# A change to a kernel

A Trainium2 kernel in raw Bass. Each change is traced through the code before it is run; then its result is given, and at the end why.

## The inputs

From the reference program:

~~~python
D_MODEL = 1024
BATCH = 1
SEQ = 128
DEPTH = 2
DEC_BATCH = 1
DEC_SEQ = 512
PAST_LEN = 128
GRID_W = 64
BLOCK = 128
ROPE_BASE = 10000.0
EPS = 1e-6
N_Q_HEADS = 8
N_KV_HEADS = 2
HEAD_DIM = 64
ATT_Q = N_Q_HEADS * HEAD_DIM
ATT_KV = N_KV_HEADS * HEAD_DIM
N_RET_HEADS = 4
RET_DK = 128
RET_DV = 128
RET_W = N_RET_HEADS * RET_DK
N_MLP_GROUPS = 4
MLP_W = 512
MLP_GC = MLP_W // N_MLP_GROUPS
N_BRANCH = 3
IN_COLS = ATT_Q + 2 * ATT_KV + 4 * RET_W + 2 * MLP_W + N_BRANCH * D_MODEL
N_MOD = 6
N_EXPERTS = 16
N_EXPERT_GROUPS = 4
EXPERTS_PER_GROUP = N_EXPERTS // N_EXPERT_GROUPS
TOP_K = 2
EXPERT_FF = 512
MOE_BLOCK = 128
kernel_name = 'hybrid_diffusion_prefix_trunk_step'
~~~

The reference program's inputs, by name, type and shape:

~~~text
x_prompt: float32 [1, 128, 1024]
x_sample: float32 [1, 512, 1024]
cache_k: float32 [1, 2, 128, 2, 64]
cache_v: float32 [1, 2, 128, 2, 64]
state_ret_fwd: float32 [1, 2, 4, 128, 128]
state_ret_bwd: float32 [1, 2, 4, 128, 128]
c: float32 [1, 1024]
c_ctx: float32 [1024]
w_mod: float32 [2, 1024, 6144]
b_mod: float32 [2, 6144]
norm1: float32 [2, 1024]
norm2: float32 [2, 1024]
w_in: float32 [2, 1024, 6912]
q_norm: float32 [2, 64]
k_norm: float32 [2, 64]
ret_decay_fwd: float32 [2, 4]
ret_decay_bwd: float32 [2, 4]
ret_gn: float32 [2, 512]
mlp_norm: float32 [2, 512]
w_spatial: float32 [2, 4, 128, 128]
b_spatial: float32 [2, 4, 128]
w_att_o: float32 [2, 512, 1024]
w_ret_o: float32 [2, 512, 1024]
w_mlp_o: float32 [2, 512, 1024]
w_out: float32 [2, 1024, 1024]
w_router: float32 [1024, 16]
b_router: float32 [16]
w_gate: float32 [2, 16, 1024, 512]
w_up: float32 [2, 16, 1024, 512]
w_down: float32 [2, 16, 512, 1024]
~~~

## The kernel

This version passes the check below. Parts that the changes do not touch are left out, as marked.

~~~python
from contextlib import ExitStack
import numpy as np
import concourse.bass as bass
from concourse import mybir
F32 = mybir.dt.float32
U32 = mybir.dt.uint32
F32R = mybir.dt.float32r
ALU = mybir.AluOpType
ACT = mybir.ActivationFunctionType
AX = mybir.AxisListType
P = 128
D = 1024
KD = D // P
LAYERS = 2
NT = 5
NS = 4
PROMPT = NT - 1
T = NT * P
GRID_W = 64
EPS = 1e-6
HQ, HKV, DH = 8, 2, 64
HR = 4
NMOD = 6
# ... lines 24 to 29 left out
PAIRS = NE // 2
OVER_PAIRS = (NBLK - NE) // 2
# ... lines 32 to 37 stand in the diff
STATES = [(0, 0), (0, 1), (0, 2), (1, 3), (1, 2), (1, 1), (0, PROMPT), (1, PROMPT)]
def rope_table(dim):
    rows = NS * P // GRID_W
    r = np.repeat(np.arange(rows, dtype=np.float32), GRID_W)
    c = np.tile(np.arange(GRID_W, dtype=np.float32), rows)
# ... lines 43 to 49 left out
def shape_tables():
    i = np.arange(P, dtype=np.float32)
    row = np.broadcast_to(i, (P, P))
    col = row.T
    persistent = [np.eye(P), (col < row), np.ones((P, P)), rope_table(DH), rope_table(P),
# ... lines 55 to 65 left out
    def __init__(self, sem, per, before=0):
        self.sem, self.per, self.before = sem, per, before
# ... lines 68 to 71 left out
        self.eng, self.sem, self.n = eng, sem, 0
# ... lines 73 to 80 left out
def trunk(nc, I, O):
    with ExitStack() as ctx:
        def sem(name):
            return ctx.enter_context(nc.semaphore(name))
        def signal(name, per, before=0):
            return Signal(sem(name), per, before)
        def sb(name, cols, dt=F32):
            return ctx.enter_context(nc.sbuf_tensor(name, [P, cols], dt))
        mod_dram = nc.dram_tensor("mod_dram", (LAYERS, 2, NMOD, D), F32, kind="Internal").ap()
# ... lines 90 to 92 left out
        base = -(-nc.sbuf_base // 32) * 32
        ring_lo = sb("ring_lo", 4 * SLOT)
        work = sb("work", 17664)
        hT = sb("hT", KD * T)
        branch = sb("branch", 3 * 4 * T)
# ... lines 98 to 108 left out
        ps = ctx.enter_context(nc.psum_tensor("ps", [P, 8, 512], F32))
        def w_(a, n):
            return work[:, a:a + n]
        slot = [ring_lo[:, s * SLOT:(s + 1) * SLOT] for s in range(4)] + [w_(0, SLOT), w_(SLOT, SLOT)]
# ... lines 113 to 117 left out
        before = take(const, P)
        ones = take(const, P)
# ... lines 120 to 150 left out
        scT = take(small, 16)
# ... lines 152 to 155 left out
        attT = branch[:, 0:4 * T].rearrange("p (c t) -> p c t", c=4)
        retT = branch[:, 4 * T:8 * T].rearrange("p (c t) -> p c t", c=4)
        cmT = branch[:, 8 * T:12 * T].rearrange("p (c t) -> p c t", c=4)
        aux = branch[:, 4 * T:8 * T]
# ... lines 160 to 169 left out
        mod_mm = sem("mod_mm")
        mod_ev = sem("mod_ev")
        mod_st = sem("mod_st")
        zeroed = sem("zeroed")
        y_zero = sem("y_zero")
        cond_in = sem("cond_in")
# ... lines 176 to 206 stand in the diff
        xs_out = signal("xs_out", 16)
        v_step = sem("dve_step")
# ... lines 209 to 224 left out
        hr_g = signal("h_joined", 2)
# ... lines 226 to 240 left out
        at_a = signal("attT_ready", NT)
# ... lines 242 to 310 left out
        def w(eng, sig, l, n):
            eng.wait_ge(sig.sem, sig.at(l, n))
        def w_loop(eng, sig, value):
            eng.wait_ge(sig.sem, value)
            eng.sem_inc(waited, 1)
        def full_at(key):
# ... lines 317 to 323 stand in the diff
                 "out0": (w_p, 2 * NT - 1), "out1": (w_p, 2 * NT)}
            for b in range(3):
                z[f"g{b}0"] = (g_p, 8 * b + 4)
                z[f"g{b}1"] = (g_p, 8 * b + 8)
                z[f"o{b}"] = (o3_p, 8 * b + 8)
            sig, n = z[name]
            return sig.sem, sig.at(l, n)
        block = ctx.enter_context(nc.Block())
        @block.sync
        def _(sp):
            def load(s, src, nk, cols):
                sp.dma_start(slot[s][:, 0:nk * cols].rearrange("p (k c) -> p k c", k=nk), src).then_inc(full[s], 16)
            def rows(ap):
                return ap.rearrange("(k p) c -> p k c", p=P)
            def source(key):
                if key[0] == "mod":
                    return rows(I["w_mod"][key[1], :, key[2] * 512:(key[2] + 1) * 512]), KD, 512
# ... lines 341 to 346 left out
                c0 = {"q": 0, "kv": 512, "qr": C_QR, "kr": C_QR + 512, "vr": C_QR + 1024, "gr": C_QR + 1536,
                      "mu": C_MU, "mv": C_MU + 512}.get(name)
                if c0 is None:
                    c0 = C_GATE + D * int(name[1]) + 512 * int(name[2])
                cols = 256 if name == "kv" else 512
                return rows(I["w_in"][l, :, c0:c0 + cols]), KD, cols
            def expert(l, e, half):
                for i, (nm, nk, cols) in enumerate((("w_gate", KD, FF), ("w_up", KD, FF), ("w_down", 4, D))):
                    src = I[nm][l:l + 1, bass.ds(e, 1)].rearrange("o e (k p) c -> p (o e k) c", p=P)
                    yield 3 * half + i, src, nk, cols
            def read_before(l, n, j, s):
                if s % 3 < 2:
                    w_loop(sp, a_p, a_p.at(l, 2 * (n - 2) + 1 + s % 3) + 4 * j)
                else:
                    w_loop(sp, y_p, y_p.at(l, 2 * (n - 2) + 2) + 4 * j)
            held = [None] * 6
            for key in plan:
                if key[0] != "experts":
# ... lines 365 to 374 stand in the diff
                l = key[1]
                tiles = [tile for half in range(2) for tile in expert(l, half, half)]
                for n in ((4, 5, 0, 1, 3, 2) if l + 1 < LAYERS else (0, 2, 3, 1, 4, 5)):
                    s, src, nk, cols = tiles[n]
                    if s < 4:
                        sp.wait_ge(*last_read(held[s]))
                    elif s == 4:
                        w(sp, h2_p, l, NT)
                        w(sp, h2_out, l, 16 * NT)
                    load(s, src, nk, cols)
                with sp.Fori(1, PAIRS) as j:
# ... lines 386 to 389 left out
                w(sp, y_p, l, 4 * PAIRS)
                n_over = sp.value_load(slots_u[0:1, N_OVER:N_OVER + 1], min_val=0, max_val=9)
# ... lines 392 to 399 left out
                with sp.Else():
                    for s in range(6):
                        sp.sem_inc(full[s], 16 * OVER_PAIRS)
# ... lines 403 to 428 left out
        mixT = w_(8192, KD * T).rearrange("p (k t) -> p k t", k=KD)
# ... lines 430 to 436 left out
        shift2 = [w_(5120, D), branch[:, 5120:6144]]
        gain2 = [w_(6144, D), branch[:, 6144:7168]]
        norm2_row = w_(7168, D)
# ... lines 440 to 446 stand in the diff
        hd = [w_(13312 + 512 * b, 512) for b in range(2)]
        hdT = [w_(14336 + 512 * b, 512) for b in range(2)]
# ... lines 449 to 451 left out
        gate2 = branch[:, 0:2 * D].rearrange("p (s d) -> p s d", s=2)
        zeros = branch[:, 8 * T:8 * T + 512]
        cond_rows = hT[0:16, 0:P]
        at[0] = 8 * T
        (r_sc, r_sel, r_mask, r_oh0, r_oh1, r_oh, r_tmp, r_masked) = (
            take(branch, NT * NE).rearrange("p (t e) -> p t e", t=NT) for _ in range(8))
        r_m1, r_n1, r_m2, r_n2 = (take(branch, NT * NG) for _ in range(4))
        r_gs = take(branch, NT * 8).rearrange("p (t e) -> p t e", t=NT)
        r_top = take(branch, NT * 8).rearrange("p (t e) -> p t e", t=NT)
        r_gi = take(branch, NT * 8).bitcast(U32).rearrange("p (t e) -> p t e", t=NT)
        r_ei = take(branch, NT * 8).bitcast(U32).rearrange("p (t e) -> p t e", t=NT)
        r_gf = take(branch, NT)
# ... lines 464 to 468 left out
        r_hi, r_ob, r_sum, r_fl = (take(branch, NT) for _ in range(4))
        r_cnt, r_ov, r_c0, r_c1, r_ex = (take(branch, NE) for _ in range(5))
        r_le = take(branch, OVER * NE).rearrange("p (b e) -> p b e", b=OVER)
        r_eo = take(branch, OVER)
        r_mod = [take(branch, NT) for _ in range(2)]
        assert at[0] <= 12 * T, at[0]
# ... lines 475 to 478 left out
        def bank(b, n=512):
            return ps[:, b, 0:n]
        def two(b):
            return ps[:, b:b + 2, :].rearrange("p b c -> p (b c)")[:, 0:T]
        def halves(b):
            return ps[:, b:b + 2, 0:T // 2]
        def in_halves(a):
# ... lines 486 to 518 stand in the diff
                    pe.wait_ge(full[s], full_at((l, name)))
# ... lines 520 to 530 stand in the diff
                for g in range(4):
                    i = pe.transpose(ps[:, 5, g * P:(g + 1) * P], ws_raw[:, g * P:(g + 1) * P], ident)
                i.then_inc(au_p.sem, 1)
                def turn_in(tt):
# ... lines 535 to 538 left out
                    for k in range(KD):
                        i = pe.transpose(ps[:, 2 * (tt % 2) + k // 4, (k % 4) * P:(k % 4 + 1) * P],
                                         xn[:, tt, k * P:(k + 1) * P], ident)
                    i.then_inc(tr_p.sem, 1)
                def project(g, name, tt, cols):
                    wt = loaded(name)
# ... lines 545 to 572 left out
                def turn_qk(tt):
# ... lines 574 to 580 left out
                    pe.transpose(ps[:, 2 + tt % 2, 0:P], src, ident).then_inc(qt_p.sem, 1)
# ... lines 582 to 588 left out
                def score(u):
# ... lines 590 to 594 left out
                    part = slice(half * DH, half * DH + DH)
                    if tt < NS:
                        pe.matmul(bank(b), qT[part, i4, tok(tt)], kT[part, 0:512], start=True, stop=True)
                        i = pe.matmul(bank(b + 1, P), qT[part, i4, tok(tt)], kT[part, 512:640], start=True, stop=True)
                    else:
                        i = pe.matmul(bank(b, P), qT[part, i4, tok(tt)], kT[part, 640:768], start=True, stop=True)
                    i.then_inc(s_p.sem, 1)
                def turn_probs(u):
# ... lines 603 to 605 left out
                    nk = 5 if u // HQ < NS else 1
                    for c in range(nk):
                        out = ps[:, 4, c * P:(c + 1) * P] if c < 4 else ps[:, 5, 0:P]
                        i = pe.transpose(out, prob[u % 2][:, c * P:(c + 1) * P], ident)
                    i.then_inc(pt_p.sem, 1)
                def values(u):
                    tt, h = divmod(u, HQ)
                    kv = 640 + DH * (h // 4)
# ... lines 614 to 619 stand in the diff
                            v = zq[:, PROMPT, kv:kv + DH]
                        elif c < NS:
                            v = zq[:, c, kv:kv + DH]
                        else:
                            v = v_cache[:, kv - 640:kv - 640 + DH]
                        i = mm(ps[:, 6 + tt % 2, h * DH:(h + 1) * DH], probT[u % 2][:, c * P:(c + 1) * P], v, c, nk)
                    i.then_inc(pv_p.sem, 1)
                def turn_att(tt):
                    w(pe, at_v, l, tt + 1)
                    for c in range(4):
                        i = pe.transpose(ps[:, 6 + tt % 2, c * P:(c + 1) * P], zq[:, tt, c * P:(c + 1) * P], ident)
                    i.then_inc(at_p.sem, 1)
                NU = NT * HQ
                w(pe, qt_a, l, NT + 1)
                score(0)
                project_split(2, "vr", NT - 1)
                for u in range(NU):
# ... lines 637 to 641 left out
                    if u >= 1:
# ... lines 643 to 648 stand in the diff
                for n, (_, tt) in enumerate(STATES):
# ... lines 650 to 652 left out
                    for h in range(HR):
                        hs = slice(h * P, (h + 1) * P)
                        i = pe.matmul(ps[:, n % 2, hs], kdec[n % 2][:, hs], zr[:, tt, 2, hs], start=True, stop=True)
                    i.then_inc(kv_p.sem, 1)
                def turn_ret(tt):
# ... lines 658 to 660 left out
                    for c in range(4):
                        i = pe.transpose(ps[:, 7, c * P:(c + 1) * P], o_tmp[:, c * P:(c + 1) * P], ident)
                    i.then_inc(rt_p.sem, 1)
                w(pe, pt_a, l, NU)
                w(pe, at_a, l, NT)
                wt = loaded("gr")
# ... lines 667 to 702 left out
                for s, name in enumerate(("mu", "mv")):
                    wt = loaded(name)
# ... lines 705 to 778 left out
                for tt in range(NT):
                    for half in range(2):
                        q = 2 * tt + half
                        wt = loaded(f"out{half}")
                        if q >= 4:
                            w(pe, x_v, l, q - 3)
                        for k in range(KD):
                            i = mm(bank(q % 4), mixT[:, k, tok(tt)], wt[:, k * 512:(k + 1) * 512], k, KD)
# ... lines 787 to 793 left out
                for tt in range(NT):
# ... lines 795 to 807 stand in the diff
                    for t2 in range(tt):
                        mm(out, ones, r_oh[:, t2, :], t2, tt + 1)
                    mm(out, before, r_oh[:, tt, :], tt, tt + 1)
# ... lines 811 to 823 stand in the diff
                    pe.wait_ge(xb_in[b].sem, xb_in[b].at(l, 16 * ((n - b) // 2 + 1)) + (16 * j if on else 0))
                    if n >= 1:
                        pe.wait_ge(xt_a.sem, xt_a.at(l, n) + (2 * j if on else 0))
                    for c in range(KD):
                        i = pe.transpose(ps[:, c // 4, (c % 4) * P:(c % 4 + 1) * P],
                                         xb[b][:, c * P:(c + 1) * P], ident)
                    i.then_inc(xt_p.sem, 1)
                def pair(j, n0, u0):
                    def got(s):
                        pe.wait_ge(full[s], 16 * j + 16 * (expert_base[l][s] + u0 + 1))
                        return slot[s]
                    def gate(b):
                        pe.wait_ge(xt_a.sem, xt_a.at(l, n0 + b + 1) + 2 * j)
                        pe.wait_ge(y_a.sem, y_a.at(l, 2 * (n0 + b) - 2) + 4 * j)
                        wt = got(3 * b)
                        for k in range(KD):
                            i = mm(bank(2 + b), xbT[b][:, k * P:(k + 1) * P], wt[:, k * 512:(k + 1) * 512], k, KD)
                        i.then_inc(a_p.sem, 1)
                    def up(b):
                        wt = got(3 * b + 1)
# ... lines 844 to 851 left out
                    def down(b):
                        pe.wait_ge(ht_v.sem, ht_v.at(l, n0 + b + 1) + 2 * j)
                        wt = got(3 * b + 2)
# ... lines 855 to 885 left out
        def _(act):
            A = act.activation
            for n, nm in enumerate(("c", "c_ctx")):
                src = I[nm].rearrange("o (k p) -> (o k) p", p=P) if nm == "c" else I[nm].rearrange("(k p) -> k p", p=P)
                act.dma_start(cond_rows[KD * n:KD * n + KD, :], src).then_inc(cond_in, 16)
            act.dma_start(const[:, :], I["persistent"]).then_inc(cond_in, 16)
# ... lines 892 to 895 left out
            A(scT, ps[:, 7, 0:16], ACT.Silu).then_inc(cond_s, 1)
            step = Steps(act, a_step)
            roots = [0]
            def root(l, ap):
# ... lines 900 to 919 stand in the diff
                    c0 = 16 * cond_of(tt)
                    for k in range(4):
                        i = A(h3[:, k, tok(tt)], ps[:, 2 * (tt % 2), k * P:(k + 1) * P], ACT.Identity,
                              bias=modc[:, c0 + k:c0 + k + 1], scale=modc[:, c0 + KD + k:c0 + KD + k + 1])
                    i.then_inc(h_a.sem, 1)
                def take_z(g):
# ... lines 926 to 935 left out
                    A(dst, bank(4 + g % 4, n), ACT.Copy, scale=(float(P) ** -0.5 if retention_k else 1.0)
                      ).then_inc(z_a.sem, 1)
# ... lines 938 to 944 stand in the diff
                    take_z(2 * tt)
# ... lines 946 to 949 left out
                step.do(A(lg, lg, ACT.Exp))
                step.do(A(lg, lg, ACT.Copy, scale=-1.0))
                for f in range(2):
                    for h in range(HR):
                        s_ = lg[:, 4 * f + h:4 * f + h + 1]
                        A(dec_q[:, f, h, :], dist[:, (4 + f) * P:(5 + f) * P], ACT.Exp, scale=s_)
                        A(dec_tmp[:, f, h, :], dist[:, 2 * f * P:(2 * f + 1) * P], ACT.Exp, scale=s_)
                    A(dec_k[:, 4 * f:4 * f + 4], lg[:, 4 * f:4 * f + 4], ACT.Exp, scale=kpos[:, f:f + 1])
                A(dec_chunk, lg, ACT.Exp, scale=float(P)).then_inc(dec_a.sem, 1)
# ... lines 959 to 962 left out
                def take_qk(tt):
# ... lines 964 to 967 left out
                    A(kT[:, k0:k0 + P], bank(2 + tt % 2, P), ACT.Copy).then_inc(qt_a.sem, 1)
# ... lines 969 to 972 left out
                def exp_unit(u):
                    n = 640 if u // HQ < NS else P
                    w(act, mx_v, l, u + 1)
                    A(prob[u % 2][:, 0:n], two(2 * (u % 2))[:, 0:n], ACT.Exp, bias=negmax[:, u:u + 1],
                      accum_out=psums[:, u:u + 1]).then_inc(e_a.sem, 1)
                def take_att(tt):
                    w(act, at_p, l, tt + 1)
                    w(act, hr_g, l, 2)
                    A(attT[:, :, tok(tt)], heads(bank(6 + tt % 2)), ACT.Copy).then_inc(at_a.sem, 1)
                NU = NT * HQ
                exp_unit(0)
                take_z(5 * NT - 1)
                for u in range(NU):
# ... lines 986 to 988 left out
                    n = 640 if u // HQ < NS else P
# ... lines 990 to 995 stand in the diff
                def take_ret(tt):
                    w(act, rt_p, l, tt + 1)
                    A(retT[:, :, tok(tt)], heads(bank(7)), ACT.Copy).then_inc(rt_ev.sem, 1)
                for tt in range(NT):
# ... lines 1000 to 1002 left out
                    A(flat(rkT), bank(3), ACT.Copy).then_inc(rk_a.sem, 1)
# ... lines 1004 to 1006 left out
                    A(sgr, bank(5), ACT.Silu).then_inc(gr_a.sem, 1)
# ... lines 1008 to 1012 left out
                for g in range(2 * NT):
                    w(act, m_p, l, g + 1)
                    A((gu if g < NT else gv)[:, g % NT, :], bank(g % 4), ACT.Gelu_apprx_tanh).then_inc(m_a.sem, 1)
                root(l, st[:, 0:NT])
                act.wait_ge(y_zero, 32)
                for tt in range(NT):
                    w(act, cm_p, l, tt + 1)
                    A(cmT[:, :, tok(tt)], heads(bank(6 + tt % 2)), ACT.Copy).then_inc(cm_a.sem, 1)
                for n in range(24):
# ... lines 1022 to 1024 left out
                    A(in_halves(sg[n % 2]), halves(2 * (n % 2)), ACT.Sigmoid).then_inc(g_a.sem, 1)
                def take_h2(tt):
                    w(act, h2_p, l, tt + 1)
                    A(h2T[:, 0:4, tok(tt)], heads(bank(4 + 2 * (tt % 2))), ACT.Copy).then_inc(h2_a.sem, 1)
                for tt in range(NT):
# ... lines 1030 to 1032 left out
                    A(sq2, xh[:, tt, :], ACT.Square, accum_out=st[:, tt:tt + 1]).then_inc(ssq2.sem, 1)
                    root(l, st[:, tt:tt + 1])
                    if tt >= 1:
                        take_h2(tt - 1)
                take_h2(NT - 1)
# ... lines 1038 to 1045 stand in the diff
                        act.wait_ge(xt_p.sem, xt_p.at(l, n + 1) + 2 * j)
                        A(xbT[b], ps[:, 0:2, :].rearrange("p b c -> p (b c)"), ACT.Copy).then_inc(xt_a.sem, 1)
                    def gate(b):
                        act.wait_ge(a_p.sem, a_p.at(l, 2 * (n0 + b) + 1) + 4 * j)
                        A(sa[b], bank(2 + b), ACT.Silu).then_inc(si_a.sem, 1)
                    def store(b):
                        act.wait_ge(y_out[b].sem, y_out[b].at(l, 16 * (n0 // 2)) + 16 * j)
                        for half in range(2):
                            act.wait_ge(y_p.sem, y_p.at(l, 2 * (n0 + b) + half + 1) + 4 * j)
                            A(yb[b][:, half * 512:half * 512 + 512], bank(2 + b if half else 7),
                              ACT.Copy).then_inc(y_a.sem, 1)
# ... lines 1057 to 1062 left out
                    take_x(0, n0 + 2)
                    store(1)
# ... lines 1065 to 1071 stand in the diff
                for b in range(2):
                    w(act, y_out[b], l, 16 * PAIRS)
# ... lines 1074 to 1084 left out
                def weigh(tt):
                    w(act, y1_in[tt % 2], l, 16 * (tt // 2 + 1))
                    A(y1[tt % 2], y1[tt % 2], ACT.Copy, scale=r_wn[0][:, tt:tt + 1]).then_inc(w0_a.sem, 1)
                weigh(0)
                for tt in range(NT):
# ... lines 1090 to 1097 stand in the diff
                        square_in(tt)
                        root(l + 1, st[:, tt:tt + 1])
        @block.vector
        def _(dve):
# ... lines 1102 to 1118 left out
            for l in range(LAYERS):
# ... lines 1120 to 1128 left out
                def modulate(tt):
                    w(V, tr_p, l, tt + 1)
                    c0 = 16 * cond_of(tt)
                    for k in range(4, KD):
                        i = TS(out=h3[:, k, tok(tt)], in0=ps[:, 2 * (tt % 2) + 1, (k - 4) * P:(k - 3) * P],
# ... lines 1134 to 1145 left out
                    i.then_inc(hs_v.sem, 1)
                def split_z(name):
# ... lines 1148 to 1154 stand in the diff
                    V.tensor_copy(high, slot[s_]).then_inc(zh_v.sem, 1)
                modulate(0)
                modulate(1)
                split_z("qr")
# ... lines 1159 to 1167 left out
                split_z("kr")
# ... lines 1169 to 1267 left out
                def split_gate(n):
                    br, c = divmod(n, KD)
                    name = f"g{br}{c // 4}"
                    V.wait_ge(full[slot_of[l, name]], full_at((l, name)))
# ... lines 1272 to 1431 left out
                w(V, tk_p, l, 1)
                V.tensor_copy(slots_u[:, 0:NTAB], ps[:, 2, 0:NTAB]).then_inc(tk_v.sem, 1)
# ... lines 1434 to 1440 stand in the diff
                        V.wait_ge(a_p.sem, a_p.at(l, 2 * (n0 + b) + 2) + 4 * j)
                        TT(out=hd[b], in0=sa[b], in1=bank(4 + b), op=ALU.mult).then_inc(hd_v.sem, 1)
# ... lines 1443 to 1457 left out
                for tt in range(NT):
# ... lines 1459 to 1465 left out
                    if l + 1 < LAYERS and tt >= 1:
                        norm_in(l + 1, tt - 1)
                if l + 1 < LAYERS:
                    norm_in(l + 1, NT - 1)
                    w(V, cb_v, l, NT)
# ... lines 1471 to 1486 stand in the diff
                G.dma_start(mod_rows[32:40, :], I["norm1"][l].rearrange("(k p) -> k p", p=P)).then_inc(aux_in.sem, 16)
                for out, nm in ((qk_gain[:, 0:DH], "q_norm"), (qk_gain[:, DH:2 * DH], "k_norm"),
                                (ret_gain, "ret_gn"), (mlp_gain, "mlp_norm"), (lg[:, 0:4], "ret_decay_fwd"),
                                (lg[:, 4:8], "ret_decay_bwd")):
                    spread(out, I[nm][l]).then_inc(aux_in.sem, 16)
                G.dma_start(ws_raw.rearrange("p (g j) -> p g j", g=4),
                            I["w_spatial"][l].rearrange("g i j -> i g j")).then_inc(aux_in.sem, 16)
                with nc.allow_non_contiguous_dma(reason="512 numbers, once per layer"):
                    G.dma_start(bs, I["b_spatial"][l].rearrange("g i -> i g")).then_inc(aux_in.sem, 16)
                G.dma_start(kc_raw, I["cache_k"][:, l].rearrange("b t h d -> (b t) (h d)")).then_inc(aux_in.sem, 16)
                G.dma_start(v_cache, I["cache_v"][:, l].rearrange("b t h d -> (b t) (h d)")).then_inc(aux_in.sem, 16)
                for n, nm in enumerate(("state_ret_fwd", "state_ret_bwd")):
                    G.dma_start(heads(s_raw[:, 512 * n:512 * n + 512]),
                                I[nm][:, l].rearrange("b h d e -> d (b h) e")).then_inc(aux_in.sem, 16)
                G.dma_start(dist, I["distances"]).then_inc(aux_in.sem, 16)
            def first_mod_rows(l):
                for cond in range(2):
                    G.dma_start(mod_rows[2 * KD * cond:2 * KD * cond + 2 * KD, :],
# ... lines 1505 to 1521 stand in the diff
                if l == 0:
# ... lines 1523 to 1526 left out
                for n, name in enumerate(("qr", "kr", "vr")):
                    s_ = slot_of[l, name]
# ... lines 1529 to 1534 stand in the diff
                    G.dma_start(O[nm][:, l].rearrange("b t h d -> (b t) (h d)"),
                                zq[:, PROMPT, 512 + P * n:640 + P * n]).then_inc(kv_out.sem, 16)
                w(G, z_p, l, 5 * NT)
                for n in range(2):
                    part = slice(4 * T * n, 4 * T * (n + 1))
                    G.tensor_tensor(out=hT[:, part], in0=h_high[n].bitcast(F32), in1=h_lo[:, part].bitcast(F32),
                                    op=ALU.add).then_inc(hr_g.sem, 1)
                if l == 0:
                    w(G, hr_g, l, 2)
                    G.memset(zeros, 0.0).then_inc(zeroed, 1)
                    G.wait_ge(zeroed, 1)
# ... lines 1546 to 1551 stand in the diff
                w(G, s_p, l, NT * HQ)
# ... lines 1553 to 1565 left out
                for n in range(2):
                    part = slice(n * 4 * T, (n + 1) * 4 * T)
                    G.tensor_tensor(out=h_lo[:, part], in0=hT[:, part], in1=h_hi[:, part].bitcast(F32),
# ... lines 1569 to 1575 stand in the diff
                w(G, g_p, l, 24)
                spread(shift2[0], mod_row_of(0, 3)).then_inc(mod2_in.sem, 16)
                spread(gain2[0], mod_row_of(0, 4)).then_inc(mod2_in.sem, 16)
                spread(norm2_row, I["norm2"][l]).then_inc(mod2_in.sem, 16)
# ... lines 1580 to 1583 left out
                for tt in range(NT):
                    w(G, h2_v, l, tt + 1)
# ... lines 1586 to 1592 stand in the diff
                if l + 1 < LAYERS:
# ... lines 1594 to 1603 left out
                gather(0, slice(0, 1))
# ... lines 1605 to 1612 stand in the diff
                    for b, n in ((1, n0 + 1), (0, n0 + 2)):
# ... lines 1614 to 1631 left out
                    w(G, xb_in[b], l, xb_in[b].per)
# ... lines 1633 to 1640 stand in the diff
                    if tt >= 2:
                        w(G, cb_v, l, tt - 1)
                    for n, (dst, sig) in enumerate(((y1[b], y1_in[b]), (y2[b], y2_in[b]))):
# ... lines 1644 to 1652 stand in the diff
                        G.dma_start(out, xr[:, tt, :]).then_inc(fin_out, 16)
            G.wait_ge(kv_out.sem, LAYERS * kv_out.per)
            G.wait_ge(st_out.sem, LAYERS * st_out.per)
            G.wait_ge(fin_out, 16 * NT)
_INS = ["x_prompt", "x_sample", "cache_k", "cache_v", "state_ret_fwd", "state_ret_bwd", "c", "c_ctx", "w_mod", "b_mod",
# ... lines 1658 to 1660 left out
_OUTS = [("y_prompt", (1, P, D)), ("y_sample", (1, NS * P, D)), ("new_k", (1, LAYERS, P, HKV, DH)),
         ("new_v", (1, LAYERS, P, HKV, DH)), ("new_sf", (1, LAYERS, HR, P, P)), ("new_sb", (1, LAYERS, HR, P, P))]
def kernel(**inputs):
# ... lines 1664 to 1674 left out
    for key, a in arrays.items():
        ins[key[3:-5]] = nc.dram_tensor(key, a.shape, _mybir.dt.from_np(a.dtype), kind="ExternalInput").ap()
# ... lines 1677 to 1681 left out
~~~

## The check

Each version is built for the chip and then run in the instruction-level simulator with its race detector on. The run must end, and the outputs must be finite and agree with the reference within bounds. A version can fail by a data race, a semaphore race, a deadlock, NaN or inf, wrong values, a read of memory that it has not written, or a refusal by the build. The simulator fills memory that was never written with NaN and refuses most reads of bytes that still belong to an earlier tile. The race detector takes semaphore waits and drains, with what follows from them, as order. Queue order serves between TensorE's matmuls and transposes, except in the row-tile case below; on another engine it does not order a compute instruction's write after an earlier compute instruction's read, whatever the distance. It also counts as data races, when nothing orders them, two engines on one PSUM bank and 32-partition quadrant, reads included; two matmuls from different row tiles of one tiling mode into one bank and quadrant; and two Pool instructions in which different Q7 cores both read or both write the same 16 partitions, the cores being counted from each operand's start partition. A wait on an engine's compute instruction covers its earlier compute instructions. Most reads of SBUF or PSUM bytes last written under another tensor's name are refused, padding included.

## Change 1, to the kernel above

~~~diff
--- before.py
+++ after.py
@@ -32,6 +32,7 @@
 SLOT = 4096
 BIG = 1.0e30
 QK_TURNS = ((0,), (1, 2), (3,), (4, 5))
+MOD_TURNS = {2: 1, 4: 2}
 DEST, N_OVER, E_OVER = NTAB, NTAB + 2 * NT, NTAB + 2 * NT + 1
 OVER = 2 * OVER_PAIRS
 BLK_IDX = E_OVER + OVER
@@ -176,31 +177,34 @@
         bias_in = sem("bias_in")
         waited = sem("waited")
         MODT = 2 * NMOD
-        MOD_A = 8
-        mixer = [("q", 0), ("kv", 1), ("qr", 2), ("kr", 0), ("vr", 2), ("gr", 0), ("mu", 1), ("mv", 3),
+        NGRP = MODT // 4
+        mixer = [("q", 0), ("kv", 1), ("qr", 2), ("kr", 0), ("vr", 2), ("mods", 1), ("mods", 2),
+                 ("gr", 0), ("mu", 1), ("mv", 3),
                  ("o0", 2), ("g00", 1), ("g01", 0), ("o1", 3), ("g10", 1), ("g11", 0),
                  ("o2", 2), ("g20", 1), ("g21", 0), ("out0", 3), ("out1", 1)]
         high_slot = {"qr": 3, "kr": 1, "vr": 3}
-        guest = {"mu": "kr", "mv": "vr"}
+        guest = {1: "kr", 3: "vr"}
+        mod_slot = {0: (0, 2, 3, 1), 1: (0, 1, 2, 3), 2: (0, 1, 2, 3)}
         uses, use_of, slot_of, plan, expert_base = [0] * 6, {}, {}, [], {}
         def planned(key, s):
             use_of[key], slot_of[key] = uses[s], s
             uses[s] += 1
             plan.append(key)
-        for t in range(MODT):
-            planned(("mod", 0, t), t % 4)
+        def planned_group(l, g):
+            for j in range(4):
+                planned(("mod", l, 4 * g + j), mod_slot[g][j])
+        planned_group(0, 0)
         for l in range(LAYERS):
             for name, s in mixer:
-                planned((l, name), s)
+                if name == "mods":
+                    planned_group(l, s)
+                else:
+                    planned((l, name), s)
             if l + 1 < LAYERS:
-                for t in range(MOD_A):
-                    planned(("mod", l + 1, t), (0, 2, 3, 1, 0, 1, 3, 2)[t])
+                planned_group(l + 1, 0)
             expert_base[l] = list(uses)
             plan.append(("experts", l))
             uses = [u + PAIRS + OVER_PAIRS for u in uses]
-            if l + 1 < LAYERS:
-                for t in range(MOD_A, MODT):
-                    planned(("mod", l + 1, t), (t - MOD_A) % 4)
         full = [sem(f"slot{s}_full") for s in range(6)]
         aux_in = signal("aux_in", 16 * 14)
         modr_in = signal("mod_rows_in", 32)
@@ -317,7 +321,7 @@
             return 16 * (use_of[key] + 1)
         def last_read(key):
             if key[0] == "mod":
-                return mod_mm, MODT * key[1] + key[2] + 1
+                return mod_mm, NGRP * key[1] + key[2] // 4 + 1
             l, name = key
             z = {"q": (z_p, 2 * NT - 1), "kv": (z_p, 2 * NT), "qr": (z_p, 3 * NT), "kr": (z_p, 4 * NT),
                  "vr": (z_p, 5 * NT), "gr": (gr_p, NT), "mu": (m_p, NT), "mv": (m_p, 2 * NT),
@@ -365,10 +369,8 @@
                     s = slot_of[key]
                     if held[s] is not None:
                         sp.wait_ge(*last_read(held[s]))
-                    if key[0] == "mod" and key[2] == MOD_A and key[1] > 0:
-                        sp.wait_ge(bias_in, 16 * (2 * key[1] + 1))
-                    if key[1] in guest:
-                        sp.wait_ge(*last_read((key[0], guest[key[1]])))
+                    if key[0] == "mod" and key[2] // 4 == 1 and s in guest:
+                        sp.wait_ge(*last_read((key[1], guest[s])))
                     load(s, *source(key))
                     held[s] = key
                     continue
@@ -440,7 +442,12 @@
         h2T = branch[:, 0:KD * T].rearrange("p (k t) -> p k t", k=KD)
         slot_oh = [w_(8192 + NT * P * n, NT * P).rearrange("p (t s) -> p t s", t=NT) for n in range(2)]
         block_oh = [w_(9472 + NT * NTAB * n, NT * NTAB).rearrange("p (t b) -> p t b", t=NT) for n in range(2)]
-        mod_batch = {0: (11264, 0), 1: (13312, 0), 2: (15360, MOD_A)}
+        def mod_area(l, g):
+            if g == 0:
+                c = 11264 if l == 0 else 13312
+                return w_(c, 512), w_(c + 512, 512)
+            c = 8 * T + 512 + 1024 * (g - 1)
+            return branch[:, c:c + 512], branch[:, c + 512:c + 1024]
         xb = [w_(8192 + D * b, D) for b in range(2)]
         xbT = [w_(10240 + D * b, D) for b in range(2)]
         sa = [w_(12288 + 512 * b, 512) for b in range(2)]
@@ -486,33 +493,31 @@
             return a.rearrange("p (s c) -> p s c", s=2)
         def cond_of(tt):
             return 1 if tt == PROMPT else 0
-        def mod_at(batch, t, part):
-            base, first = mod_batch[batch]
-            c = base + (t - first) * 512
-            return work[part, c:c + 512]
         def tok(tt):
             return slice(tt * P, (tt + 1) * P)
         @block.tensor
         def _(pe):
             def mm(out, lhsT, rhs, k, n):
                 return pe.matmul(out, lhsT, rhs, start=(k == 0), stop=(k == n - 1))
-            def mod_tile(batch, l, t):
-                n = l * MODT + t
-                if n >= 2:
-                    pe.wait_ge(mod_ev, n - 1)
-                s = slot_of["mod", l, t]
-                pe.wait_ge(full[s], full_at(("mod", l, t)))
-                out = ps[0:2, 4 + t % 2, :]
+            def mod_group(l, g, b):
+                pe.wait_ge(bias_in, 16 * (NGRP * l + g + 1))
+                for j in range(4):
+                    key = ("mod", l, 4 * g + j)
+                    pe.wait_ge(full[slot_of[key]], full_at(key))
                 for k in range(KD):
-                    pe.matmul(out, scT[:, k:16:KD], slot[s][:, k * 512:(k + 1) * 512], start=(k == 0), stop=False)
-                pe.matmul(out, ones[64:65, 0:2], mod_at(batch, t, slice(64, 65)), start=False,
-                          stop=True).then_inc(mod_mm, 1)
+                    for j in range(4):
+                        wt = slot[slot_of["mod", l, 4 * g + j]]
+                        pe.matmul(ps[32 * j:32 * j + 2, b, :], scT[:, k:16:KD], wt[:, k * 512:(k + 1) * 512],
+                                  start=(k == 0), stop=False)
+                bias = mod_area(l, g)[0]
+                for j in range(4):
+                    i = pe.matmul(ps[32 * j:32 * j + 2, b, :], ones[32 * j:32 * j + 1, 0:2],
+                                  bias[32 * j:32 * j + 1, :], start=False, stop=True)
+                i.then_inc(mod_mm, 1)
             pe.wait_ge(cond_in, 16 * 3)
             pe.transpose(ps[:, 7, 0:16], cond_rows, ident[0:16, 0:16]).then_inc(cond_t, 1)
             pe.wait_ge(cond_s, 1)
-            pe.wait_ge(bias_in, 16)
-            for t in range(MODT):
-                mod_tile(0, 0, t)
+            mod_group(0, 0, 4)
             for l in range(LAYERS):
                 def loaded(name):
                     s = slot_of[l, name]
@@ -520,11 +525,8 @@
                     return slot[s]
                 if l > 0:
                     w(pe, hd_v, l - 1, NB2)
-                    pe.wait_ge(bias_in, 16 * (2 * l + 1))
-                    for t in range(MOD_A, MODT):
-                        mod_tile(2, l, t)
                     w(pe, y_a, l - 1, 2 * NB2)
-                pe.wait_ge(mod_ev, MODT * (l + 1))
+                pe.wait_ge(mod_ev, MODT * l + 4)
                 w(pe, aux_in, l, aux_in.per)
                 w(pe, modr_in, l, 32)
                 pe.transpose(ps[:, 4, 0:40], mod_rows, ident[0:40, 0:40]).then_inc(au_p.sem, 1)
@@ -614,6 +616,8 @@
                     w(pe, pt_a, l, u + 1)
                     if h == 0 and tt >= 2:
                         w(pe, at_a, l, tt - 1)
+                    if h == 0 and tt in MOD_TURNS:
+                        pe.wait_ge(mod_ev, MODT * l + 4 + 4 * MOD_TURNS[tt])
                     nk = 5 if tt < NS else 1
                     for c in range(nk):
                         if tt == PROMPT:
@@ -643,6 +647,10 @@
                         values(u - 1)
                     if u >= 11 and (u - 11) % HQ == 0:
                         turn_att((u - 11) // HQ)
+                    if u % HQ == 6 and u // HQ + 1 in MOD_TURNS:
+                        tt = u // HQ + 1
+                        w(pe, at_a, l, tt - 1)
+                        mod_group(l, MOD_TURNS[tt], 6 + tt % 2)
                 values(NU - 1)
                 turn_att(NT - 1)
                 w(pe, e_a, l, NU)
@@ -795,13 +803,8 @@
                     for k in range(KD):
                         i = mm(ps[:, 0, tt * NE:(tt + 1) * NE], h2T[:, k, tok(tt)], w_rt[:, k * NE:(k + 1) * NE], k, KD)
                 i.then_inc(lo_p.sem, 1)
-                def next_mods(first, last):
-                    if l + 1 < LAYERS:
-                        for t in range(first, last):
-                            mod_tile(1, l + 1, t)
                 if l + 1 < LAYERS:
-                    pe.wait_ge(bias_in, 16 * (2 * l + 2))
-                next_mods(0, 3)
+                    mod_group(l + 1, 0, 4)
                 w(pe, oh_v, l, 1)
                 for tt in range(NT):
                     out = ps[:, 1, tt * NE:(tt + 1) * NE]
@@ -811,13 +814,11 @@
                 for tt in range(NT):
                     i = mm(ps[:, 1, 80:96], ones, r_oh[:, tt, :], tt, NT)
                 i.then_inc(rk_p2.sem, 1)
-                next_mods(3, 6)
                 for n in range(2):
                     w(pe, tab_v, l, n + 1)
                     for tt in range(NT):
                         i = mm(ps[:, 2, 0:NTAB], slot_oh[n][:, tt, :], block_oh[n][:, tt, :], n * NT + tt, 2 * NT)
                 i.then_inc(tk_p.sem, 1)
-                next_mods(6, MOD_A)
                 w(pe, tk_v, l, 1)
                 def turn_x(b, n, j=None):
                     on = 0 if j is None else 1
@@ -900,20 +901,20 @@
                 roots[0] += 1
                 act.wait_ge(ms_v.sem, roots[0])
                 A(ap, ap, ACT.Sqrt).then_inc(rt_a.sem, 1)
-            def take_mod(batch, l, t):
-                act.wait_ge(mod_mm, l * MODT + t + 1)
-                A(mod_at(batch, t, slice(0, 2)), ps[0:2, 4 + t % 2, :], ACT.Copy).then_inc(mod_ev, 1)
+            def take_mods(l, g, b):
+                act.wait_ge(mod_mm, l * NGRP + g + 1)
+                rows = mod_area(l, g)[1]
+                for j in range(4):
+                    A(rows[32 * j:32 * j + 2, :], ps[32 * j:32 * j + 2, b, :], ACT.Copy).then_inc(mod_ev, 1)
             def square_in(tt):
                 A(sq1, xr[:, tt, :], ACT.Square, accum_out=st[:, tt:tt + 1]).then_inc(ssq1.sem, 1)
             act.wait_ge(xin, 32)
             for tt in range(NT):
-                take_mod(0, 0, tt)
                 if tt >= 1:
                     act.wait_ge(ssq1.sem, tt)
                 square_in(tt)
                 root(0, st[:, tt:tt + 1])
-            for t in range(NT, MODT):
-                take_mod(0, 0, t)
+            take_mods(0, 0, 4)
             for l in range(LAYERS):
                 def modulate(tt):
                     w(act, tr_p, l, tt + 1)
@@ -938,7 +939,7 @@
                 w(act, mc_v, l, 2)
                 if l > 0:
                     w(act, cb_v, l - 1, NT)
-                act.wait_ge(mod_st, 32 * (l + 1))
+                act.wait_ge(mod_st, 64 * (NGRP * l + 1))
                 modulate(0)
                 modulate(1)
                 for tt in range(NT):
@@ -990,6 +991,9 @@
                     A(probT[u % 2][:, 0:n], two(4)[:, 0:n], ACT.Copy).then_inc(pt_a.sem, 1)
                     if u >= 12 and (u - 12) % HQ == 0:
                         take_att((u - 12) // HQ)
+                    if u % HQ == 7 and u // HQ + 1 in MOD_TURNS:
+                        tt = u // HQ + 1
+                        take_mods(l, MOD_TURNS[tt], 6 + tt % 2)
                 take_att(NT - 1)
                 A(sf_st[0], s_raw[:, 0:512], ACT.Copy).then_inc(st_a.sem, 1)
                 A(sb_st[NS - 1], s_raw[:, 512:1024], ACT.Copy).then_inc(st_a.sem, 1)
@@ -1038,8 +1042,7 @@
                 w(act, lo_p, l, 1)
                 A(flat(r_sc), bank(0, NT * NE), ACT.Sigmoid).then_inc(sc_a.sem, 1)
                 if l + 1 < LAYERS:
-                    for t in range(MOD_A):
-                        take_mod(1, l + 1, t)
+                    take_mods(l + 1, 0, 4)
                 w(act, tk_v, l, 1)
                 def pair(j, n0):
                     def take_x(b, n):
@@ -1065,7 +1068,7 @@
                 w(act, xt_p, l, 1)
                 A(xbT[0], ps[:, 0:2, :].rearrange("p b c -> p (b c)"), ACT.Copy).then_inc(xt_a.sem, 1)
                 if l + 1 < LAYERS:
-                    act.wait_ge(mod_st, 16 * (2 * l + 3))
+                    act.wait_ge(mod_st, 64 * (NGRP * (l + 1) + 1))
                 with act.Fori(0, PAIRS) as j:
                     pair(j, 0)
                 n_over = act.value_load(slots_u[0:1, N_OVER:N_OVER + 1], min_val=0, max_val=9)
@@ -1090,8 +1093,6 @@
                     if tt + 1 < NT:
                         weigh(tt + 1)
                     if l + 1 < LAYERS:
-                        if tt < MODT - MOD_A:
-                            take_mod(2, l + 1, MOD_A + tt)
                         w(act, cb_v, l, tt + 1)
                         if tt >= 1:
                             w(act, ssq1, l + 1, tt)
@@ -1148,7 +1149,7 @@
                     s_ = slot_of[l, name]
                     V.wait_ge(full[s_], full_at((l, name)))
                     if name == "qr":
-                        V.wait_ge(mod_mm, MODT * (l + 1))
+                        V.wait_ge(mod_mm, NGRP * l + 1)
                     else:
                         w(V, z_p, l, 2 * NT if name == "kr" else 3 * NT)
                     high = slot_r[high_slot[name]]
@@ -1434,7 +1435,7 @@
                 w(V, de_v, l, 1)
                 w(V, tk_v, l, 1)
                 if l + 1 < LAYERS:
-                    V.wait_ge(mod_st, 16 * (2 * l + 3))
+                    V.wait_ge(mod_st, 64 * (NGRP * (l + 1) + 1))
                 def pair(j, n0):
                     for b in range(2):
                         V.wait_ge(si_a.sem, si_a.at(l, n0 + b + 1) + 2 * j)
@@ -1471,16 +1472,17 @@
         @block.gpsimd
         def _(pool):
             G = pool
-            def load_bias(batch, l):
-                base, first = mod_batch[batch]
-                n = (MODT, MOD_A, MODT - MOD_A)[batch] * 512
-                G.dma_start(work[64:65, base:base + n], I["b_mod"][l:l + 1, first * 512:first * 512 + n]
+            def load_bias(l, g):
+                G.dma_start(mod_area(l, g)[0][0:P:32, :],
+                            I["b_mod"][l, 2048 * g:2048 * (g + 1)].rearrange("(j c) -> j c", j=4)
                             ).then_inc(bias_in, 16)
-            def store_mods(batch, l, t0, t1):
-                base, first = mod_batch[batch]
-                G.wait_ge(mod_ev, l * MODT + t1)
-                G.dma_start(mod_dram[l].rearrange("s m d -> s (m d)")[:, t0 * 512:t1 * 512],
-                            work[0:2, base + (t0 - first) * 512:base + (t1 - first) * 512]).then_inc(mod_st, 16)
+            def store_mods(l, g):
+                rows = mod_area(l, g)[1]
+                for j in range(4):
+                    G.wait_ge(mod_ev, l * MODT + 4 * g + j + 1)
+                    c = (4 * g + j) * 512
+                    G.dma_start(mod_dram[l].rearrange("s m d -> s (m d)")[:, c:c + 512],
+                                rows[32 * j:32 * j + 2, :]).then_inc(mod_st, 16)
             def spread(out, ap):
                 return G.dma_start(out, ap.partition_broadcast(P))
             def layer_inputs(l):
@@ -1505,17 +1507,15 @@
                                 mod_dram[l, cond, 0:2, :].rearrange("m (k p) -> (m k) p", p=P)
                                 ).then_inc(modr_in.sem, 16)
             load_bias(0, 0)
-            G.wait_ge(full[1], 16)
             G.dma_start(xr[:, 0:NS, :], I["x_sample"].rearrange("o (t p) d -> p (o t) d", p=P)).then_inc(xin, 16)
             G.dma_start(xr[:, PROMPT, :], I["x_prompt"].rearrange("o p d -> (o p) d")).then_inc(xin, 16)
             G.dma_start(w_rt.rearrange("p (k e) -> p k e", k=KD),
                         I["w_router"].rearrange("(k p) e -> p k e", p=P)).then_inc(const_in, 16)
             G.dma_start(b_rt, I["b_router"].partition_broadcast(P)).then_inc(const_in, 16)
             layer_inputs(0)
-            store_mods(0, 0, 0, 4)
-            G.wait_ge(mod_st, 16)
+            store_mods(0, 0)
+            G.wait_ge(mod_st, 64)
             first_mod_rows(0)
-            store_mods(0, 0, 4, MODT)
             for l in range(LAYERS):
                 def mod_row_of(cond, m):
                     return mod_dram[l, cond, m, :]
@@ -1529,6 +1529,8 @@
                     w(G, zh_v, l, n + 1)
                     G.tensor_tensor(out=slot_r[s_], in0=slot[s_], in1=slot_r[high_slot[name]].bitcast(F32),
                                     op=ALU.subtract).then_inc(zl_g.sem, 1)
+                for g in range(1, NGRP):
+                    load_bias(l, g)
                 w(G, qk_v, l, NT)
                 w(G, z_a, l, 2 * NT)
                 for n, nm in enumerate(("new_k", "new_v")):
@@ -1546,6 +1548,8 @@
                     for half in range(2):
                         G.dma_start(y_dram[NE * P:NBLK * P, half * 512:half * 512 + 512].rearrange("(b p) d -> p b d", p=P),
                                     zeros.unsqueeze(1).broadcast_to([P, OVER, 512])).then_inc(y_zero, 16)
+                for g in range(1, NGRP):
+                    store_mods(l, g)
                 w(G, rr_v, l, NS)
                 w(G, z_a, l, 5 * NT)
                 w(G, dec_a, l, 1)
@@ -1569,7 +1573,7 @@
                                     op=ALU.subtract
                                     ).then_inc(hl_g.sem, 1)
                 w(G, xs_out, l, 16)
-                G.wait_ge(mod_st, 32 * (l + 1))
+                G.wait_ge(mod_st, 64 * NGRP * (l + 1))
                 w(G, cm_v, l, NT)
                 for cond in range(2):
                     spread(gate1[:, cond, :], mod_row_of(cond, 2)).then_inc(res_in.sem, 16)
@@ -1586,7 +1590,7 @@
                     G.dma_start(h2_dram[tok(tt), :], h2[:, tt, :]).then_inc(h2_out.sem, 16)
                 if l + 1 < LAYERS:
                     w(G, ssq2, l, NT)
-                    load_bias(1, l + 1)
+                    load_bias(l + 1, 0)
                 w(G, lo_p, l, 1)
                 for cond in range(2):
                     spread(gate2[:, cond, :], mod_row_of(cond, 5)).then_inc(g2_in.sem, 16)
@@ -1605,8 +1609,8 @@
                 w(G, idx_g, l, 1)
                 fetch(0)
                 if l + 1 < LAYERS:
-                    store_mods(1, l + 1, 0, MOD_A)
-                    G.wait_ge(mod_st, 16 * (2 * l + 3))
+                    store_mods(l + 1, 0)
+                    G.wait_ge(mod_st, 64 * (NGRP * (l + 1) + 1))
                     first_mod_rows(l + 1)
                 def pair(j, n0):
                     w_loop(G, xt_p, xt_p.at(l, n0 + 1) + 2 * j)
@@ -1633,8 +1637,6 @@
                 w(G, y_p, l, 2 * NB2)
                 for b in range(2):
                     w(G, y_out[b], l, y_out[b].per)
-                if l + 1 < LAYERS:
-                    load_bias(2, l + 1)
                 G.wait_ge(y_zero, 32)
                 for tt in range(NT):
                     b = tt % 2
@@ -1644,9 +1646,7 @@
                         c = DEST + NT * n + tt
                         G.indirect_dma_start(dst, None, y_dram, bass.IndirectOffsetOnAxis(ap=slots_u[:, c:c + 1], axis=0)
                                              ).then_inc(sig.sem, 16)
-                if l + 1 < LAYERS:
-                    store_mods(2, l + 1, MOD_A, MODT)
-                else:
+                if l + 1 == LAYERS:
                     for tt in range(NT):
                         w(G, cb_v, l, tt + 1)
                         out = O["y_sample"][0, tok(tt), :] if tt < NS else O["y_prompt"][0]
~~~

### Trace

1. Hunks in order:
 - `MOD_TURNS = {2: 1, 4: 2}` is added.
 - The slot plan now holds three groups of four mod tiles. Groups 1 and 2 sit inside the mixer after `vr`.
 - `last_read` of a mod key becomes `NGRP * l + g + 1`.
 - The sync load loses its wait on `bias_in` and gets a new `guest` rule.
 - `mod_batch` in `work` gives way to `mod_area`: `work` for group 0, `branch` for groups 1 and 2.
 - `mod_group` replaces `mod_tile`, with four column tiles in one bank (4 or 6).
 - `values` and the attention loops take groups 1 and 2; the mods in the experts phase shrink.
 - `take_mods` on ScalarE makes four copies.
 - Vector and Pool counts on `mod_mm` and `mod_st` change.
 - `load_bias` and `store_mods` move: the bias loads for g=1,2 follow the `zl_g` loop, and the stores follow the `y_zero` part.

2. Counts. NMOD=6 gives MODT=12 and NGRP=3. `mod_ev` rises by 4 per group, so layer 0 reaches 4, 8, 12; `MODT * l + 4 + 4 * MOD_TURNS[tt]` asks for 8 at tt=2 and 12 at tt=4. `mod_st` rises by 64 per group: `64 * (NGRP * l + 1)` is 64 for l=0 and 256 for l=1, and `64 * NGRP * (l + 1)` is 192 and 384. `bias_in` goes 16, 32, 48 in layer 0 and 64 for (1,0), the order in which Pool issues the loads. `16 * (NGRP * l + g + 1)` agrees. The totals fit.

3. Are the operands legal? `ps[32*j:32*j+2, b, :]` starts at 0, 32, 64, 96, each its own column tile; the bias uses `ones[32*j:32*j+1, 0:2]` with `bias[32*j:32*j+1, :]`, a K=1 row tile at 32j. The Trainium skill's PSUM page makes the zero region a bank times the quadrants written, so the interleaved `start=(k == 0)` of one j leaves the others' bits alone. In one quadrant the main matmuls use all 128 rows and only one 32-row tile adds bias; no two row tiles of one mode meet in a quadrant. Bank width is 512 fp32, exactly 2 KiB. Closed.

4. Does bank 6 collide in attention? `u % HQ == 6` with tt=2 gives u=14. Bank 6 last held tt=0: `turn_att(0)` at u=11, `take_att(0)` on ScalarE at u=12. `w(pe, at_a, l, tt - 1)` waits for 1. `values(16)` comes at u=17 and waits `mod_ev` 8, given by `take_mods` at ScalarE's u=15. For tt=4: u=30, `at_a` 3 from `take_att(2)` at u=28; `values(32)` at u=33 waits 12, given at u=31. The bank is ordered and ScalarE needs nothing later from TensorE, so no cycle appears in the printed lines.

5. Slots of groups 1 and 2. Group 1 takes slots 0 (held `kr`, z_p 20), 1 (guest `kr`, z_p 20), 2 (`vr`, z_p 25), 3 (guest `vr`, z_p 25). Group 2 waits for `mod_mm` of group 1, that is 2 in layer 0. `gr` in slot 0 waits for `mod_mm` 3, reached at u=30, before `loaded("gr")`. These close.

6. The removed sync wait on `bias_in` stood before the first load after the experts, and Pool gave that increment after `w(G, y_p, l, 2 * NB2)`. Now `q` of layer 1 goes into slot 0 there. Whether another wait on the last experts' reads follows the `Else` lies in lines 403 onward, which are left out. This stays open and carries no weight alone.

7. Where do the new areas lie? T = 5*128 = 640, so 8T = 5120 and 12T = 7680. Group 1: bias at branch columns 5632:6144, rows at 6144:6656. Group 2: bias at 6656:7168, rows at 7168:7680. All are inside the third 4T block, which is `cmT`, and after `zeros` at 5120:5632. No column passes 7680.

8. Who else uses that block before the bias DMAs? Earlier layers' router tensors end before `cb_v`; the Vector stream that gives `zh_v` comes after `cb_v`, so those reads are behind. `cmT` itself is written much later, after `mod_st` 192 only on the Pool side, yet the groups finish in attention, well ahead.

9. What of the high part of h? The join reads `in0=h_high[n].bitcast(F32)` in two separate parts of 4T columns. Its definition is left out, but printed users bound it. `take_att` waits `w(act, hr_g, l, 2)` before it writes `attT`, branch 0:4T, so a source of the join lies there. `aux` holds 4T:8T in the same phase. And Pool's own `w(G, hr_g, l, 2)` stands directly before `G.memset(zeros, 0.0)`, branch 5120:5632: a write kept behind Pool's own join. The destination `hT` and the `zeros` tensor are different buffers, so that wait serves only if a join source occupies branch 8T on. Two parts of 2560 columns, 0:2560 and 5120:7680, fit exactly around `aux`.

10. Where do the bias loads stand against that join? Pool order: three `zl_g` subtractions, then `for g in range(1, NGRP): load_bias(l, g)`, then `w(G, qk_v, l, NT)`, `w(G, z_p, l, 5 * NT)`, then the two joins. From the subtractions on, the only waits before the DMAs are `zh_v` 1..3. The third high part is made while `vr` is still to be projected: its Vector wait is z_p 3NT = 15, whereas `vr` ends at 25. So the DMA writes branch 5632:6144 and 6656:7168 on partitions 0, 32, 64, 96 while TensorE still reads the high part for `kr` and `vr`, and before Pool's own join reads columns 5120:7680.

11. Could some wait order it? The DMA is issued from the Pool queue and starts as soon as issued; z_p 25 and `hr_g` 2 are waited on only later. No `load_bias` line waits on either. `bias_in` is waited on only by `mod_group` at u=14. Nothing orders the DMA's write against the TensorE reads or the join's read; bias numbers can also land in h.

12. The stores come after the join and wait on `mod_ev`, so they are sound. `take_mods` runs at u=15, and `mod_group` there follows z_p 25 through the slot loads, but the join itself is not in that chain, a lesser second gap.

13. Forecast: the bias loads of groups 1 and 2 meet the still-live high part of h in the third branch block, in layer 0 on every schedule. The block's use is inferred from the waits around `zeros` and `attT`, which leaves some doubt. The detector would report unordered accesses before any output is compared; the open slot question of step 6 would point to the same class.

Verdict before the run: it fails with a data race (chance of passing: 12 in 100).

### Result

The version failed with a data race.

~~~text
RaceCondition: Single-core race (core 0)
WRITE(branch) without proper synchronization with prior op READ(h_high1_59) which is PE instruction #299, but this WRITE is only synchronized with PE instructions through #282. The current op is SDMA packets on SWDGE queue 0 (qPoolDynamic) engines 4,5,6,7 (#26 on engine 0).
Prior Instruction I-866 :  PE Matmult out=[dt.float32@ps_set+3584:[[4096, 128], [1, 512]]] in=[dt.float32r@slot0_rounded_49_set+2560:[[4096, 128], [1, 512]], dt.float32r@h_high1_59_set+640:[[2560, 128], [1, 128]]] start_tensor_calc=False stop_tensor_calc=False tile_size=(128, 128) tile_position=(0, 0) 
Current Instruction I-11731 :  PL DMACopy out=[dt.float32@branch_set+5632:[[245760, 4], [1, 512]]] in=[dt.float32@in_b_mod_dram_set+2048:[[512, 4], [1, 512]]] queue=qPoolDynamic mode=Copy oob_is_err=True cce_op=AluOpType.bypass single_packet=False ant_dge_precooked=False  update:S[bias_in]+=16
~~~

## Trying a fix

Step 10 found it: the write to `branch` from column 5632 is `load_bias(0, 1)`, and `h_high1` is the live source; TensorE order reached #282, the read is #299. Loads must follow `hr_g`; `bias_in`, `mod_st` and `y_p` guards need mending too.

~~~diff
--- before.py
+++ after.py
@@ -370,4 +370,6 @@
                     if held[s] is not None:
                         sp.wait_ge(*last_read(held[s]))
+                    if key[1] == "q" and key[0] > 0:
+                        w(sp, y_p, key[0] - 1, 2 * NB2)
                     if key[0] == "mod" and key[2] // 4 == 1 and s in guest:
                         sp.wait_ge(*last_read((key[1], guest[s])))
@@ -501,5 +503,5 @@
                 return pe.matmul(out, lhsT, rhs, start=(k == 0), stop=(k == n - 1))
             def mod_group(l, g, b):
-                pe.wait_ge(bias_in, 16 * (NGRP * l + g + 1))
+                pe.wait_ge(bias_in, 16 * (NGRP * l + (NGRP if g else 1)))
                 for j in range(4):
                     key = ("mod", l, 4 * g + j)
@@ -996,4 +998,5 @@
                         take_mods(l, MOD_TURNS[tt], 6 + tt % 2)
                 take_att(NT - 1)
+                act.wait_ge(mod_st, 64 * NGRP * (l + 1))
                 A(sf_st[0], s_raw[:, 0:512], ACT.Copy).then_inc(st_a.sem, 1)
                 A(sb_st[NS - 1], s_raw[:, 512:1024], ACT.Copy).then_inc(st_a.sem, 1)
@@ -1530,6 +1533,4 @@
                     G.tensor_tensor(out=slot_r[s_], in0=slot[s_], in1=slot_r[high_slot[name]].bitcast(F32),
                                     op=ALU.subtract).then_inc(zl_g.sem, 1)
-                for g in range(1, NGRP):
-                    load_bias(l, g)
                 w(G, qk_v, l, NT)
                 w(G, z_a, l, 2 * NT)
@@ -1549,4 +1550,7 @@
                         G.dma_start(y_dram[NE * P:NBLK * P, half * 512:half * 512 + 512].rearrange("(b p) d -> p b d", p=P),
                                     zeros.unsqueeze(1).broadcast_to([P, OVER, 512])).then_inc(y_zero, 16)
+                w(G, hr_g, l, 2)
+                for g in range(1, NGRP):
+                    load_bias(l, g)
                 for g in range(1, NGRP):
                     store_mods(l, g)
~~~

After `hr_g` the high part is dead. Both later bias loads share `bias_in` unordered, so groups 1 and 2 now wait for 48 in layer 0. ScalarE waits for the stores before `cmT` overwrites their rows, and sync waits for the last expert reads before `q` of layer 1. No printed wait closes a cycle, since Pool's loads need nothing past z_p 25. Left-out users of the block or slots remain the risk. Chance of passing: 72 in 100.

The patched version passed the check.

The run confirms the patched version in the simulator (it was not run on a chip). Moving the loads behind `hr_g` cures the race; the fold into groups stays. Three other changes of order, the `y_p` wait on sync, the higher `bias_in` count and the `mod_st` wait on ScalarE, were not tested alone. "need mending too" is a guess at left-out lines for `mod_st` and `y_p`. The patch orders a little more than the data asks: group 1 waits for group 2's load, because both count on one semaphore, and ScalarE waits before the state copies. As far as the printed lines show, a wait beside `y_zero` would do there; where the tensors written in between lie is left out.

## Why change 1 failed

A DMA write needs a semaphore path, or for the issuing engine's own reads an explicit drain, after every earlier compute instruction that reads the bytes it overwrites; the rule comes from the code, the check and the message. Before the change the biases lay in `work`, row 64, apart from the high part of h, so no such path was needed. A chip could be harmed too (not run): Pool issues the DMA with no wait for these reads, so bias numbers can replace h in four partitions.

The trace in hindsight. Step 10 decided it, with step 9's inference of where `h_high` lies; its definition is left out.

Step 12 is false: "the join itself is not in that chain, a lesser second gap". `take_att(0)` runs on ScalarE at u = 12 with `w(act, hr_g, l, 2)`, before `take_mods` at u = 15. Neither the failing nor the patched version has that gap.

Step 11 is false in "only by `mod_group` at u=14": the call for group 2 at u = 30 waits on `bias_in` too, and so do the calls for group 0. None of these waits orders the DMA's write after the reads, so the forecast stands.

Step 2 falls short in "agrees. The totals fit": the totals do add up, but two bias DMAs are in flight on `bias_in`, so 32 can be met by increments of both before group 1 has landed. The Trainium skill's DMA page warns of this. In the patched version both groups wait for 48 in layer 0 and 96 in layer 1.

Steps 6 and 8 rested on left-out lines. Step 8's "the groups finish in attention, well ahead" names a distance and not an order, and step 12's "so they are sound" covers only the start of the stores: `mod_ev` lets them be issued, but does not tell that they have read their rows before `cmT` is written. The patched version adds a `y_p` wait for the slots and a `mod_st` wait ahead of `cmT`, so its pass does not tell whether either point was already ordered.

To carry over. When a DMA's target moves into a buffer that is reused, list every reader of the old contents up to the last, the issuing engine's own included, and check that a wait ahead of the DMA covers it in every layer.
